# A change to a kernel

A Trainium2 kernel in Tile. Each change is traced through the code before it is run; then its result is given, and at the end why.

## The inputs

From the reference program:

~~~python
D_MODEL = 1024
BATCH = 1
SEQ = 256
DEPTH = 1
PLE_DIM = 256
RMS_EPS = 1e-6
A_HEAD_DIM = 64
A_HEADS = D_MODEL // 128
A_WIDTH = A_HEADS * A_HEAD_DIM
MOBA_BLOCK = 256
MOBA_TOPK = 3
Q_CHUNK = 16
REL_BUCKETS = 32
REL_MAX_EXACT = REL_BUCKETS // 2
REL_MAX_DIST = 128
B_HEAD_DIM = 64
B_HEADS = D_MODEL // 128
B_WIDTH = B_HEADS * B_HEAD_DIM
DECAY_RANK = 64
ICLR_RANK = 64
GN_EPS = 64e-5
A_COLS = 4 * A_WIDTH
RW_COLS = 4 * B_WIDTH + DECAY_RANK + ICLR_RANK
IN_COLS = A_COLS + RW_COLS + 2 * D_MODEL
DEPTH_2 = 2
MLA_HEADS = 4
QK_NOPE = 128
QK_ROPE = 64
V_HEAD = 128
Q_RANK = 384
KV_RANK = 256
ROPE_THETA = 10000.0
Q_BLOCK = 128
HG_HEADS = 4
HG_KEY = 128
HG_VAL = 128
HG_CHUNK = 64
MLA_WIDTH = MLA_HEADS * V_HEAD
HG_WIDTH = HG_HEADS * HG_VAL
HG_FDIM = HG_HEADS * HG_KEY
MIX_WIDTH = MLA_WIDTH + HG_WIDTH
IN_COLS_2 = Q_RANK + KV_RANK + QK_ROPE + 2 * HG_FDIM + 2 * HG_WIDTH
DENSE_FF = 2816
N_EXPERTS = 8
TOP_K = 2
EXPERT_FF = 3584
N_DENSE = (DEPTH_2 + 1) // 2
def setup_inputs(seed=0):
    out = dict(first_inputs(seed))
    for name, value in second_inputs(seed + 1).items():
        if name != "x":
            out[name + "_2"] = value
    return out
def setup_inputs(seed=0):
    import zlib
    import numpy as np
    out = dict(_drawn_inputs(seed))
    spreads = {}
    factors = {'ln_x_b': 2.746,
     'mix_norm_2': 3.002,
     'q_a_norm_2': 8.0,
     'kv_a_norm_2': 5.475,
     'hg_out_norm_2': 4.654,
     'ffn_norm_2': 8.0,
     'hg_lower_bounds_2': 3.458}
    for name, (base, spread) in spreads.items():
        noise = np.random.default_rng([zlib.crc32(name.encode()), seed]).standard_normal(out[name].shape)
        drawn = base * np.exp(spread * noise) if base else spread * noise
        out[name] = __import__('jax').numpy.asarray(drawn.astype(out[name].dtype))
    for name, factor in factors.items():
        out[name] = (out[name] * factor).astype(out[name].dtype)
    return out
~~~

## The kernel

This version passes the check below. Parts that the changes do not touch are left out, as marked.

~~~python
import functools
import math
from contextlib import ExitStack
import numpy as np
import concourse.bass as bass
import concourse.tile as tile
from concourse import mybir
from concourse._compat import with_exitstack
RANK = [0, 1, 5, 2, 6, 3, 7, 4]
FEW = 5
SLOTS = [128 if r < FEW else 64 for r in RANK]
def shape_constants():
# ... lines 13 to 15 left out
    ident = np.eye(128, dtype=f)
# ... lines 17 to 28 left out
    S, T = np.meshgrid(i, i, indexing="ij")
# ... lines 30 to 32 left out
    inv = (10000.0 ** (-np.arange(0, 64, 2) / 64.0)).astype(f)
# ... lines 34 to 51 left out
def layouts(inputs):
# ... lines 53 to 57 left out
    gu = np.stack([np.asarray(inputs[f"moe_w_{s}_2"])[0].reshape(8, 4, 2, 128, 7, 512) for s in ("gate", "up")], 1)
    out["moe_gu"] = np.ascontiguousarray(gu.transpose(0, 5, 2, 1, 4, 3, 6)).reshape(8, 7, 4, 2, 128, 1024)
    return out
def column_of(shapes, names):
    at, n = {}, 0
    for s in names:
        at[s] = n
# ... lines 65 to 73 left out
P, T = 128, 256
# ... lines 75 to 81 left out
EPS, EPSGN = 1e-6, 64e-5
class Builder:
    def __init__(self, ctx, tc, a):
        self.ctx, self.tc, self.nc, self.a = ctx, tc, tc.nc, a
        pool = lambda name, bufs, **k: ctx.enter_context(tc.tile_pool(name=name, bufs=bufs, **k))
        self.cp = pool("const", 1)
        self.wr = pool("weights", NR)
        self.ap = pool("acts", NA)
        self.sp = pool("small", 2)
        self.ps = pool("psum", 3, space=PSUM)
        self.dr = pool("scratch", 1, space=bass.MemoryType.DRAM)
        self.queue = []
        self.uid = 0
# ... lines 95 to 107 left out
    def half(self, s="h", n=64, dt=F32):
        t = self.ap.tile([P, 512], dt, tag="h", name=self.name(s), bufs=NH)
        return t.rearrange("p (i t) -> p i t", t=n)
    def small(self, n, s="s", bufs=None, dt=F32):
        return self.sp.tile([P, n], dt, tag=f"{s}{n}", name=self.name(s), bufs=bufs)
    def mm(self):
        return self.ps.tile([P, 512], F32, tag="mm", name=self.name("mm"))
    def sm(self):
        return self.ps.tile([P, 512], F32, tag="sm", name=self.name("sm"))
    def at(self):
        return self.ps.tile([P, 512], F32, tag="at", name=self.name("at"), bufs=2)
# ... lines 119 to 122 left out
    def after(self, line, gen, ahead=0):
# ... lines 124 to 126 left out
        return self.later(gen, ahead=ahead)
    def fill(self, n=1):
        for _ in range(n):
            for entry in list(self.queue):
                line, ahead = entry
# ... lines 132 to 147 left out
        for _ in gen:
            self.fill(per)
    def load_w(self, src, kc, n, spread=None, raw=None, ready=False):
# ... lines 151 to 165 left out
    def wsrc(self, w, r0, kc, c0, n):
        return w[r0:r0 + P * kc, c0:c0 + n].rearrange("(k p) n -> p k n", p=P)
    def pass3(self, out, wh, wl, xh, xl, first, last):
        mm = self.nc.tensor.matmul
        mm(out, wh, xh, start=first, stop=False)
        mm(out, wh, xl, start=False, stop=False)
        mm(out, wl, xh, start=False, stop=last)
    def span(self, x, kcs, w, c0, nts, bank, k0, kk, load=None, first=None, last=None):
        xh, xl = x
        gw = nts * P
        first = k0 == 0 if first is None else first
        last = k0 + kk == kcs if last is None else last
# ... lines 178 to 203 left out
    def dense_late(self, x, kcs, w, n, evac, wait=3, order=(0, 1)):
        half = kcs // 2
# ... lines 206 to 222 left out
    def dense_tok(self, x, kcs, w, c0, dst, rt):
        xh, xl = x
        mm = self.nc.tensor.matmul
        outs = [self.mm() for _ in range(2)]
        for k0 in range(0, kcs, 2):
            wh, wl = self.load_w(self.wsrc(w, k0 * P, 2, c0, 512), 2, 512)
# ... lines 229 to 239 left out
    def setup(self):
# ... lines 241 to 251 left out
        self.ident = cp.tile([P, P], F32, name="ident")
# ... lines 253 to 264 left out
        for i, (parts, _) in enumerate(groups):
# ... lines 266 to 269 left out
    def spread(self, inv, heads, width, bank=None):
# ... lines 271 to 283 left out
    def head_inv(self, sq, heads, width, scale, bias, newton=True, floor=None):
# ... lines 285 to 294 left out
        inv = self.small(16, "inv")[:, :2 * heads]
# ... lines 296 to 319 left out
    def split(self, parts, gain=None, s="x"):
        nc = self.nc
        hs, ls = [], []
        k0 = 0
# ... lines 324 to 354 left out
    ps = B.at()
    for _ in range(n):
        B.nc.tensor.matmul(ps[:, :r.shape[-1]], l, r, start=True, stop=True)
def warm(B, x, func):
    w = B.small(2, "warm")
    B.nc.scalar.activation(w[0:1, 0:1], x, AF.Square)
    B.nc.scalar.activation(w[0:1, 1:2], w[0:1, 0:1], func)
class Norm:
    def __init__(self, B, nfeat, s="rstd"):
        self.B, self.nfeat, self.s, self.acc = B, nfeat, s, [None] * len(nfeat)
    def add(self, x, i=0):
        B, nc = self.B, self.B.nc
# ... lines 367 to 375 left out
        B, nc, m, s = self.B, self.B.nc, len(self.nfeat), self.s
# ... lines 377 to 388 left out
class Normed:
    def __init__(self, B, X, gain):
        self.B, self.X, self.gain = B, X, gain
        self.h, self.l = [], []
        self.norm = Norm(B, [1024])
        self.x = (lambda k: self.h[k // 4][:, k % 4, :]), (lambda k: self.l[k // 4][:, k % 4, :])
    def pair(self, k0):
        return self.X[k0 // 4][:, k0 % 4:k0 % 4 + 2, :]
    def split(self, k0):
        B, nc = self.B, self.B.nc
# ... lines 399 to 416 left out
        B.nc.scalar.activation(t, y, AF.Tanh, scale=0.5)
        B.nc.vector.scalar_tensor_tensor(y, t, 1.0, y, op0=ALU.add, op1=ALU.mult)
AT1 = 300
KAPPA = math.exp(-0.5)
def residual_in(B):
    X = [B.act4("X"), B.act4("X")]
    def loads():
# ... lines 424 to 432 left out
    B.blk64, B.anti, B.llmask = t[:, 0:128], t[:, 128:256], t[:, 256:384]
    B.eye64 = t[:, 384:448]
    B.tm = [t[:, 448 + 64 * i:512 + 64 * i] for i in range(6)]
    B.tmt = [t2[:, i, :] for i in range(6)]
    B.ups = B.half("ups", 512)[:, 0, :]
# ... lines 438 to 446 left out
    ps = B.at()
# ... lines 448 to 451 left out
    B.strips = d
    yield
def attention(B, q, k, va, y):
    nc = B.nc
    for h in range(8):
        if h % 2 == 0:
            hank = B.half("hank", 256)
            d = B.strips
            src = bass.AP(tensor=d.tensor, offset=d.offset + h * 384, ap=[[1, 128], [384, 2], [1, 256]])
            nc.sync.dma_start(hank, src)
        hs = slice(64 * (h % 2), 64 * (h % 2) + 64)
        yield from softmax_pv(B, [(q[hs, h // 2, :], k[hs, h // 2, :])], (B.anti, hank[:, h % 2, :]),
                              [va[:, j, h * 64:(h + 1) * 64] for j in range(2)], hs, y[hs, h // 2, :], None)
def softmax_pv(B, qk, bias, vs, rows, out, causal, scale=1.0, bank=None):
    nc = B.nc
    bank = bank or B.at
    ps = bank()
# ... lines 469 to 494 left out
    pt = bank()
# ... lines 496 to 507 left out
def rwkv(B, R, K, V, wd, Y):
    nc, v = B.nc, B.v1
    mm = nc.tensor.matmul
# ... lines 511 to 530 left out
    inv = B.head_inv(sq, 8, 64, 1.0, None, floor=1e-24)
    yield
    for b, ps in enumerate(B.spread(inv, 8, 64)):
# ... lines 534 to 541 left out
    nc.scalar.activation(e1, cs, AF.Exp, scale=-KAPPA)
    nc.vector.tensor_sub(sig, cs, sig)
    e3 = sig
    nc.scalar.activation(e3, sig, AF.Exp, scale=-KAPPA)
    e2 = cs
    nc.scalar.activation(e2, cs, AF.Exp, scale=KAPPA)
# ... lines 548 to 574 left out
        ps = B.sm().rearrange("p (a t) -> p a t", t=T)
# ... lines 576 to 586 left out
        ps = B.sm().rearrange("p (a t) -> p a t", t=T)
# ... lines 588 to 591 left out
    inv = B.head_inv(sqt, 8, 64, 1.0 / 64, EPSGN)
    yield
    for b, ps in enumerate(B.spread(inv, 8, 64)):
# ... lines 595 to 600 left out
def rwkv_core(B, ar, bk, V, e1, Y):
    nc = B.nc
    mm = nc.tensor.matmul
# ... lines 604 to 612 left out
        ps = i8(B.sm())
# ... lines 614 to 616 left out
        ps = i8(B.sm())
# ... lines 618 to 642 left out
        ps = i8(B.sm())
# ... lines 644 to 669 left out
    X, W, G, N0, RW = (B.half(s) for s in ("X", "W", "G", "N0", "RW"))
# ... lines 671 to 673 left out
    ps = each(lambda o, i, h: mm(o, Tt[rows(h), i, :], X[rows(h), i, :], start=True, stop=True))
# ... lines 675 to 682 left out
    ps = each(lambda o, i, h: mm(o, W[rows(h), i, :], LM(i, h)[rows(h), 0:64], start=True, stop=True))
# ... lines 684 to 686 left out
    S = {1: iv(N0, 0)}
    for c in range(1, 3):
        ps = B.sm()[:, :P].rearrange("p (h t) -> p h t", t=64)
# ... lines 690 to 704 left out
def block1(B, start):
    nc, a, v = B.nc, B.a, B.v1
    w_in = a["w_in"][0]
    X, loads = residual_in(B)
# ... lines 709 to 727 left out
    wd = B.small(T, "wd", bufs=1)
# ... lines 729 to 745 left out
    B.later(rwkv(B, cr, ck, cv, wd, yb), ahead=AHEAD)
# ... lines 747 to 770 left out
        nc.scalar.activation(g, g, AF.Tanh, scale=0.5)
# ... lines 772 to 775 left out
        nc.vector.scalar_tensor_tensor(o, o, 1.0, ps, op0=ALU.add, op1=ALU.mult)
    def second(nt, n, ps):
        o = gb[nt // 4][:, nt % 4:nt % 4 + n, :]
        nc.vector.scalar_tensor_tensor(o, o, 1.0, ps, op0=ALU.add, op1=ALU.mult)
# ... lines 780 to 790 left out
    copy = lambda dst, s=1.0: (lambda nt, n, ps: nc.scalar.activation(dst[nt // 4][:, nt % 4:nt % 4 + n, :], ps, AF.Copy,
                                                                      scale=s))
    B.later(start)
    B.run(B.dense(ms, 8, a["w_out"][0], 0, 1024, copy(y, 0.25)))
    _, r = B.rstds([(y, 1024)], "rstd")[0]
    X, loads = residual_in(B)
    for _ in loads:
# ... lines 798 to 803 left out
    for kc in range(8):
# ... lines 805 to 808 left out
    hs = B.split(X, s="h")
    nxt = Normed(B, X, lambda k: B.v2("mix_norm_2", k))
    def ple(nt, n, ps):
        t = B.half("t", T)[:, :n, :]
        nc.scalar.activation(t, ps, AF.Tanh, scale=0.5)
# ... lines 814 to 823 left out
def start2(B):
# ... lines 825 to 827 left out
    B.swap, B.causal, rc = t[:, 0:128], t[:, 128:256], t[:, 896:898]
    B.hmask = [t[:, 256 + 128 * i:384 + 128 * i] for i in range(5)]
    lb = cp.tile([P, 8], F32, name="lb")
    B.lb, B.omlb = lb[:, 0:4], lb[:, 4:8]
    l0 = B.half("lbs", 512)[:, 0, 0:16]
    x0, x1 = B.v2("hg_lower_bounds_2", 0, 4), B.v2("hg_lower_bounds_2", 4, 4)
# ... lines 834 to 848 left out
    nc.sync.dma_start(pi_, bass.AP(tensor=pos.tensor, offset=pos.offset, ap=[[0, P], [1, T]]))
# ... lines 850 to 872 left out
    warm(B, B.cos[0:1, 0:1], AF.Sqrt)
def rope(B, x):
    nc = B.nc
    n = x.shape[1]
    ps = B.at()[:, :n * T].rearrange("p (n t) -> p n t", t=T)
    tmp = B.half("ropet", T)[:, :n, :]
    nc.tensor.matmul(ps, B.swap, x, start=True, stop=True)
# ... lines 880 to 882 left out
def hgrn_scores(B, l, q, z, A0, A1):
    nc = B.nc
    mm, V = nc.tensor.matmul, nc.vector
    k, g = B.tmp4("k"), B.tmp4("g")
    nc.scalar.activation(k, z, AF.Sigmoid, scale=-1.0)
# ... lines 888 to 891 left out
    if l:
        for h in range(4):
            V.tensor_scalar(z[:, h], z[:, h], B.omlb[:, h:h + 1], B.lb[:, h:h + 1], op0=ALU.mult, op1=ALU.add)
            nc.scalar.activation(k[:, h], k[:, h], AF.Copy, scale=B.omlb[:, h:h + 1])
# ... lines 896 to 899 left out
    for j in range(2):
        ps = B.sm().rearrange("p (h t) -> p h t", h=4)
        for h in range(4):
            mm(ps[:, h, :], tile(k, j)[:, h], tile(q, j)[:, h], start=True, stop=True)
        V.tensor_mul(dst[j], ps, B.ident[:, None, :].to_broadcast([P, 4, P]))
# ... lines 905 to 910 left out
    for lv in range(8):
        m = 1 << lv
        if lv == 7:
            ps = B.sm().rearrange("p (h t) -> p h t", h=4)
            for h in range(4):
                mm(ps[:, h, :], ke[:, h, 0:P], qe[:, h, P:], start=True, stop=True)
            nc.scalar.copy(A0[:, :, P:], ps)
            yield
            break
        ps = B.sm().rearrange("p (j h t) -> p j h t", j=2, h=4)
# ... lines 921 to 934 left out
        nxt = B.half("et", 512)[:, 0, :512 // m]
        V.tensor_mul(nxt, two[:, :, 0], two[:, :, 1])
        et = nxt
        yield
        for j in range(2):
# ... lines 940 to 944 left out
            else:
                for n in range(0, P, 2 * m):
                    nc.scalar.copy(dst[j][n:n + m, :, n + m:n + 2 * m], ps[n:n + m, j, :, :m])
        yield
def hgrn_out(B, l, A0, A1, iv, out):
    nc = B.nc
    mm = nc.tensor.matmul
    sq = B.tmp4("osq")
    for pair in range(2):
        s = slice(2 * pair, 2 * pair + 2)
        ps = B.sm().rearrange("p (h t) -> p h t", h=2)
# ... lines 956 to 962 left out
    inv = B.head_inv(sq, 4, 128, 1.0 / 128, EPS)
    yield
    for pair, ps in enumerate(B.spread(inv, 4, 128)):
        s = slice(2 * pair, 2 * pair + 2)
        nc.vector.tensor_mul(out[:, s], out[:, s], ps)
    yield
def mixer(B, l, X, N, done, ahead=lambda: None):
    nc, a, v = B.nc, B.a, B.v2
    mm = nc.tensor.matmul
# ... lines 972 to 978 left out
    A0, A1 = B.act("A0").rearrange("p (h t) -> p h t", h=4), B.half("A1", 128)
# ... lines 980 to 983 left out
    line = B.later(hgrn_scores(B, l, hq, hf, A0, A1), ahead=HAHEAD)
    cq, ckv = B.act4("cq"), B.act4("ckv")
    B.run(B.dense(xs, 8, w, 0, 384, plain(cq)), PER)
    def load_kv(k0, kk):
        def spread(r3, hi_, lo_):
            m = kk * 384
            h3, l3 = (t[:, :m].rearrange("p (k n) -> p k n", k=kk) for t in (hi_, lo_))
            for d, n, s in ((0, 320, 0), (320, 64, 256)):
                nc.scalar.copy(h3[:, :, d:d + n], r3[:, :, s:s + n])
                nc.vector.tensor_sub(l3[:, :, d:d + n], r3[:, :, s:s + n], h3[:, :, d:d + n].bitcast(F32))
            return h3, l3
        return B.load_w(B.wsrc(w, k0 * P, kk, 384, 320), kk, 320, spread)
    B.run(B.dense(xs, 8, w, 384, 384, plain(ckv), step=384, load=load_kv), PER)
    kpe = ckv[:, 2, :]
    cqs = B.split([cq[:, 0:3]], lambda k: v("q_a_norm_2", l * 3 + k), "cq")
    cks = B.split([ckv[:, 0:2]], lambda k: v("kv_a_norm_2", l * 2 + k), "ck")
    (_, rq), (rkt, rk) = B.rstds([([cq[:, 0:3]], 384), ([ckv[:, 0:2]], 256)], "rq")
    rope(B, ckv[:, 2:3, :])
    qn, qpe = B.act4("qn"), B.half("qpe", T)
    def load_q(k0, kk):
        def spread(r3, hi_, lo_):
            r4 = r3[:, 0, :].rearrange("p (h n) -> p h n", n=192)
            for s0, s1, d0 in ((0, 128, 0), (128, 192, 512)):
                h3, l3 = (t[:, d0:d0 + 4 * (s1 - s0)].rearrange("p (h n) -> p h n", h=4) for t in (hi_, lo_))
                nc.scalar.copy(h3, r4[:, :, s0:s1])
                nc.vector.tensor_sub(l3, r4[:, :, s0:s1], h3.bitcast(F32))
            return hi_[:, None, :768], lo_[:, None, :768]
        return B.load_w(B.wsrc(a["w_q_b_2"][l], k0 * P, 1, 0, 768), 1, 768, spread)
# ... lines 1012 to 1021 left out
    wkv = [B.load_w(B.wsrc(a["w_kv_b_2"][l], k * P, 1, 0, 1024), 1, 1024) for k in range(2)]
    xh, xl = cks
    banks = B.banks(4)
    for k in range(2):
        hv, lv = (x[:, 0, :] for x in wkv[k])
        for h in range(4):
            c = slice(h * 256, h * 256 + 128)
            B.pass3(banks[h // 2][:, h % 2, :], hv[:, c], lv[:, c], xh(k), xl(k), k == 0 and h % 2 == 0, k == 1 and h % 2 == 1)
# ... lines 1030 to 1032 left out
    outs = [B.mm() for _ in range(2)]
    for k in range(2):
        hv, lv = (x[:, 0, :].rearrange("p (h n) -> p h n", n=256)[:, :, 128:256] for x in wkv[k])
        for tt in range(2):
            ts = slice(tt * P, tt * P + P)
            mm(outs[tt], xh(k)[:, ts], hv, start=k == 0, stop=False)
            mm(outs[tt], xh(k)[:, ts], lv, start=False, stop=False)
            mm(outs[tt], xl(k)[:, ts], hv, start=False, stop=k == 1)
    for i in range(2):
        nc.scalar.activation(vt[:, i, :], outs[i], AF.Copy, scale=rkt[:, i:i + 1])
    B.fill(PER)
    B.run(B.dense(cqs, 3, None, 0, 768, qout, step=768, load=load_q), PER)
    ao = B.act4("ao")
    def head(h):
        hs = slice(64 * (h % 2), 64 * (h % 2) + 64)
        return softmax_pv(B, [(qn[:, h, :], kn[:, h, :]), (qpe[hs, h // 2, :], kpe[hs, :])], None,
                          [vt[:, j, h * P:(h + 1) * P] for j in range(2)], slice(0, P), ao[:, h, :], B.causal,
                          192 ** -0.5, (B.at, B.sm)[h // 2])
    def heads():
        yield from together(*(head(h) for h in range(4)))
        if l:
            warm(B, ao[0:1, 3, 0:1], AF.Sqrt)
    B.later(heads(), ahead=AHEAD)
    oh, ol = B.act4("oh", F32R), B.act4("ol", F32R)
    def gate(nt, n, ps):
        while line:
            B.fill()
        s = slice(nt, nt + n)
# ... lines 1061 to 1063 left out
        nc.scalar.copy(oh[:, s], ro[:, s])
        nc.vector.tensor_sub(ol[:, s], ro[:, s], oh[:, s].bitcast(F32))
    B.run(B.dense(xs, 8, w, 2240, 512, gate), PER)
    ahead()
    B.drain()
    rh, rl = (lambda k: oh[:, k, :]), (lambda k: ol[:, k, :])
    ah, al = B.split([ao], s="o")
    ahead()
    os_ = (lambda k: ah(k) if k < 4 else rh(k - 4)), (lambda k: al(k) if k < 4 else rl(k - 4))
    B.run(B.dense_late(os_, 8, a["w_out_2"][l], 1024, residual(B, X, done), order=(1, 0)))
def residual(B, X, done=None):
    def f(nt, n, ps):
        x = X[nt // 4][:, nt % 4:nt % 4 + n, :]
        B.nc.vector.tensor_add(x, ps, x)
        if done:
            done(nt)
    return f
def ffn(B, X, N, done):
    nc, a, v = B.nc, B.a, B.v2
    xs = N.x
    N.finish()
    r = N.r
    FF = 2816
    hh = [B.act4("hh", F32R) for _ in range(6)]
    hl = [B.act4("hl", F32R) for _ in range(6)]
    for g0 in range(0, FF, 256):
        G = B.half("G", T)
        def gate(nt, n, ps, G=G):
            nc.vector.tensor_mul(G, ps, B.bc(r, n))
            nc.scalar.activation(G, G, AF.Silu)
        def up(nt, n, ps, G=G, g=g0 // 256):
            t = B.half("t", T)
            nc.vector.tensor_mul(t, ps, B.bc(r, n))
            nc.vector.tensor_mul(t, t, G)
            s = slice(2 * (g % 2), 2 * (g % 2) + 2)
            nc.scalar.copy(hh[g // 2][:, s, :], t)
            nc.vector.tensor_sub(hl[g // 2][:, s, :], t, hh[g // 2][:, s, :].bitcast(F32))
        B.run(B.dense(xs, 8, a["dense_w_gate_2"][0], g0, 256, gate))
        B.run(B.dense(xs, 8, a["dense_w_up_2"][0], g0, 256, up))
    warm(B, hh[5][0:1, 1, 0:1].bitcast(F32), AF.Sqrt)
    hid = (lambda k: hh[k // 4][:, k % 4, :]), (lambda k: hl[k // 4][:, k % 4, :])
    B.run(B.dense(hid, 22, a["dense_w_down_2"][0], 0, 1024, residual(B, X, done)))
# ... lines 1106 to 1147 stand in the diff
            self.tiles[e, key] = functools.partial(self.B.load_w, src, kc, w, raw=raw, ready=True)
    def split(self, n=1):
        for _ in range(n):
            key = self.keys.pop(0)
            parts = self.tiles[key]()
            self.tiles[key] = lambda parts=parts: parts
    def get(self, key):
        while key not in self.tiles:
            self.fetch()
        while key in self.keys:
            self.split()
        return self.tiles.pop(key)()
class Router:
    def __init__(self, B, X):
        nc, a = B.nc, B.a
        self.B, self.X = B, X
        c3, c3r = B.half("c3", 512)[:, 0, :416], B.half("c3r", 256, F32R)[:, 0, :]
        nc.sync.dma_start(c3, a["c3"])
        self.iota, self.iota2 = c3[:, 128:256], c3[:, 256:384]
        self.tie, self.eid, self.ranks, self.slots = (c3[:, 384 + 8 * i:392 + 8 * i] for i in range(4))
        self.before, self.each = (c3r[:, s:s + P] for s in (0, 128))
        nc.vector.tensor_copy(self.before, c3[:, 0:128])
        nc.vector.tensor_copy(self.each, B.ones)
        rw = B.small(64, "rw", bufs=1)
        nc.sync.dma_start(rw.rearrange("p (k e) -> p k e", e=E), a["moe_router_2"][0].rearrange("(k p) e -> p k e", p=P))
        r3 = rw.rearrange("p (k e) -> p k e", e=E)
        nc.vector.tensor_mul(r3, r3, B.v2("ffn_norm_2", 8, 8)[:, :, None].to_broadcast([P, 8, E]))
        self.rw = rw
        self.xt = self.ht = self.acc = None
        self.ss = B.small(8, "ss", bufs=1).rearrange("p (t k) -> p t k", t=2)
    def chunk(self, k0):
        B, nc = self.B, self.B.nc
        mm = nc.tensor.matmul
        if k0 == 0:
            self.ht = [[B.act("ht", F32R) for _ in range(2)] for _ in range(2)]
            self.acc = B.at()
        x = self.X[k0 // 4][:, k0 % 4:k0 % 4 + 2, :]
        for i in range(2):
            k = k0 + i
            for tt in range(2):
                ts = slice(tt * P, tt * P + P)
                mm(self.acc[:, tt * E:(tt + 1) * E], x[:, i, ts], self.rw[:, k * E:(k + 1) * E],
                   start=k == 0 and tt == 0, stop=k == 7 and tt == 1)
        pt = B.sm().rearrange("p (t i n) -> p t i n", t=2, i=2)
        for tt in range(2):
            for i in range(2):
                nc.tensor.transpose(pt[:, tt, i, :], x[:, i, tt * P:tt * P + P], B.ident)
        for tt in range(2):
            x = pt[:, tt].rearrange("p i n -> p (i n)")
            h, l = (y[:, k0 * P:(k0 + 2) * P] for y in self.ht[tt])
            nc.scalar.copy(h, x)
            nc.vector.tensor_sub(l, x, h.bitcast(F32))
        for tt in range(2):
            x = pt[:, tt].rearrange("p i n -> p (i n)")
            sq = B.half("sq", 512)[:, 0, :T]
            nc.scalar.activation(sq, x, AF.Square, accum_out=self.ss[:, tt, k0 // 2:k0 // 2 + 1])
    def finish(self):
        B, nc = self.B, self.B.nc
        mm, V = nc.tensor.matmul, nc.vector
        h = self.ht[1][0]
        busy(B, h[:, 896:1024], h[:, 512:1024], BUSY)
        W = B.small(192, "route", bufs=1)
        self.gates, self.gates0 = (B.small(32, s, bufs=1).rearrange("p (t e g) -> p t e g", t=2, g=2)
                                   for s in ("gates", "gates0"))
        t3 = lambda i: W[:, 16 * i:16 * i + 16].rearrange("p (t e) -> p t e", e=E)
        L, idx, key, oh1, oh2, L2, g1, pos, p1 = (t3(i) for i in range(9))
# ... lines 1214 to 1216 left out
        b8 = lambda x: x[:, :, None].to_broadcast([P, 2, E])
        V.tensor_copy(idx, self.iota[:, None, 0:E].to_broadcast([P, 2, E]))
        V.tensor_scalar(idx, idx, -100.0, None, op0=ALU.add)
        V.tensor_copy(L, self.acc[:, 0:16].rearrange("p (t e) -> p t e", e=E))
        def first(l, m, oh):
            V.tensor_reduce(m, l, axis=AX.X, op=ALU.max)
            V.tensor_tensor(key, l, b8(m), op=ALU.is_equal)
            V.tensor_mul(key, idx, key)
            V.tensor_reduce(i1, key, axis=AX.X, op=ALU.min)
# ... lines 1226 to 1230 left out
        mask = mr.rearrange("p (t e) -> p t e", e=E)
        V.tensor_add(mask, oh1, oh2)
        pr = B.sm()
        p3 = pr[:, :16].rearrange("p (t e) -> p t e", e=E)
        mm(pr[:, :16], self.before, mr, start=True, stop=False)
        mm(p3[:, 1], self.each, mr[:, 0:E], start=False, stop=False)
        mm(pr[:, 16:24], self.each, mr[:, 0:E], start=False, stop=False)
        mm(pr[:, 16:24], self.each, mr[:, E:2 * E], start=False, stop=True)
# ... lines 1239 to 1243 left out
        big = O[:, 64:128].rearrange("p (q e) -> p q e", e=E)
        self.sel = sel = O[:, 128:192].rearrange("p (q e) -> p q e", e=E)
        prod = B.half("prod", 512)[:, 0, :128].rearrange("p (t q e) -> p t q e", t=2, e=E)
        rows = lambda x: x[:, None, :].to_broadcast([P, E, E])
        cols = lambda x: x[:, :, None].to_broadcast([P, E, E])
# ... lines 1249 to 1256 left out
        self.pos0, self.pos = pos, O[:, 192:208].rearrange("p (t e) -> p t e", e=E)
# ... lines 1258 to 1260 left out
        who = B.small(8, "who", bufs=1, dt=I32)
        V.tensor_copy(who, idf)
        self.who = who
        def gating():
            rt = B.small(2, "rstdt")
            V.tensor_reduce(rt, self.ss, axis=AX.X, op=ALU.add)
            nc.scalar.activation(rt, rt, AF.Sqrt, bias=B.eps6, scale=1.0 / 1024)
            V.reciprocal(rt, rt)
            V.tensor_copy(self.gates[:, :, :, 1], rt[:, :, None].to_broadcast([P, 2, E]))
            V.tensor_copy(self.gates0[:, :, :, 1], rt[:, :, None].to_broadcast([P, 2, E]))
# ... lines 1271 to 1282 left out
            V.tensor_tensor(big, cols(self.slots), sel, op=ALU.mult)
# ... lines 1284 to 1289 left out
    def residual(self):
        B = self.B
        self.xt = [B.act("xt") for _ in range(2)]
        for x, (h, l) in zip(self.xt, self.ht):
            B.nc.vector.tensor_add(x, h.bitcast(F32), l.bitcast(F32))
def dispatch(B, R, pair, pos, gates, slots, out):
    nc = B.nc
    mm = nc.tensor.matmul
    D = B.half("D", 512, F32R)[:, 0, :].rearrange("p (t s) -> p t s", t=2)
    for tt in range(2):
        for j in range(2):
            nc.vector.tensor_scalar(D[:, tt, j * P:(j + 1) * P], R.iota if slots[2 * pair + j] == P else R.iota2,
                                    pos[:, tt, 2 * pair + j:2 * pair + j + 1], None, op0=ALU.is_equal)
    if R.gating:
        R.gating()
        R.gating = None
    place = lambda: (B.tmp, B.raw)[pair % 2]("xh", F32R)
    xh = [[place().rearrange("p (k s) -> p k s", s=T) for _ in range(2)] for _ in range(2)]
    out["xh"] = xh
    for k2 in range(4):
        ps = (B.at if pair == 0 and k2 > 1 else B.sm)().rearrange("p (k s) -> p k s", s=T)
        for i in range(2):
            k = k2 * 2 + i
            for tt in range(2):
                for half in range(2):
                    mm(ps[:, i, :], R.ht[tt][half][:, k * P:(k + 1) * P], D[:, tt, :], start=tt + i + half == 0,
                       stop=tt + i + half == 3)
        for i in range(2):
            k = k2 * 2 + i
            g = B.v2("ffn_norm_2", 8 + k)
            h, l = (xh[half][k // 4][:, k % 4, :] for half in range(2))
            nc.scalar.activation(h, ps[:, i, :], AF.Copy, scale=g)
            few = [slots[2 * pair + j] < P for j in range(2)]
            if not any(few):
                nc.vector.scalar_tensor_tensor(l, ps[:, i, :], g, h.bitcast(F32), op0=ALU.mult, op1=ALU.subtract)
                continue
            for j in range(2):
                s = slice(j * P + 64 * few[j], (j + 1) * P)
                to = h if few[j] else l
                nc.vector.scalar_tensor_tensor(to[:, s], ps[:, i, s], g, h[:, s].bitcast(F32), op0=ALU.mult,
                                               op1=ALU.subtract)
        yield
    pg = B.sm()
    for j in range(2):
        for tt in range(2):
            mm(pg[:, 2 * j:2 * j + 2], D[:, tt, j * P:(j + 1) * P].bitcast(F32), gates[:, tt, 2 * pair + j, :],
               start=tt == 0 and j == 0, stop=tt == 1 and j == 1)
    sg = B.small(4, "sg", bufs=3)
    nc.vector.tensor_copy(sg, pg[:, 0:4])
    out["sg"] = sg
    yield
    pt = B.sm()
    for j in range(2):
        for tt in range(2):
            nc.tensor.transpose(pt[:, j * T + tt * P:j * T + (tt + 1) * P], D[:, tt, j * P:(j + 1) * P].bitcast(F32), B.ident)
    DT = B.half("DT", 512, F32R)[:, 0, :].rearrange("p (e t) -> p e t", e=2)
# ... lines 1346 to 1463 stand in the diff
    DT, sg = S["DT"], S["sg"][:, 2 * j:2 * j + 1]
    yh, yl = B.tmp("yh", F32R), B.tmp("yl", F32R)
    for n in range(2):
        s = slice(n * 512, n * 512 + 512)
        nc.scalar.activation(yh[:, s], dn[n], AF.Copy, scale=sg)
        nc.vector.scalar_tensor_tensor(yl[:, s], dn[n], sg, yh[:, s].bitcast(F32), op0=ALU.mult, op1=ALU.subtract)
    yield
    for n in range(2):
        for tt in range(2):
            s = slice(n * 512, n * 512 + 512)
            ps = B.sm()
            mm(ps, DT[:, j, tt * P:(tt + 1) * P], yh[:, s], start=True, stop=False)
            mm(ps, DT[:, j, tt * P:(tt + 1) * P], yl[:, s], start=False, stop=True)
            nc.vector.tensor_add(R.xt[tt][:, s], R.xt[tt][:, s], ps)
            if last is not None:
                last.part(tt, n)
    yield
class Finish:
    def __init__(self, B, xt, gain):
        self.B, self.xt, self.gain = B, xt, gain
        self.o = [B.act("o") for _ in range(2)]
        self.ss = B.small(4, "fss", bufs=1)
    def part(self, tt, n):
        B, nc = self.B, self.B.nc
        s = slice(n * 512, n * 512 + 512)
        ss, o = self.ss[:, 2 * tt:2 * tt + 2], self.o[tt]
        sq = B.half("fsq", 512)[:, 0, :]
        nc.scalar.activation(sq, self.xt[tt][:, s], AF.Square, accum_out=ss[:, n:n + 1])
        if n == 0:
            return
        nc.vector.tensor_mul(o[:, :512], self.xt[tt][:, :512], self.gain[:, :512])
        nc.vector.tensor_add(ss[:, 0:1], ss[:, 0:1], ss[:, 1:2])
        nc.scalar.activation(ss[:, 0:1], ss[:, 0:1], AF.Sqrt, bias=B.eps6, scale=1.0 / 1024)
        nc.vector.reciprocal(ss[:, 0:1], ss[:, 0:1])
        nc.scalar.activation(o[:, :512], o[:, :512], AF.Copy, scale=ss[:, 0:1])
# ... lines 1499 to 1530 stand in the diff
    R.finish()
    def gain():
        g, f = B.raw("gfin"), a["final_norm_2"]
        nc.sync.dma_start(g, bass.AP(tensor=f.tensor, offset=f.offset, ap=[[0, P], [1, 1024]]))
        return g
    for q in range(1, E):
        ahead.who[q] = nc.values_load(R.who[0:1, q:q + 1], engines=(mybir.EngineType.SP,), min_val=0, max_val=E - 1,
                                      skip_runtime_bounds_check_because="the sum of a one-hot row times 0 .. 7")
    experts(B, R, R.pos, R.gates, SLOTS, gain, ahead)
    most = nc.values_load(R.most[0:1, 0:1], min_val=0, max_val=256)
    with B.tc.If(most > 0):
        pos2 = B.small(16, "pos2", bufs=1).rearrange("p (t e) -> p t e", e=E)
        nc.vector.tensor_sub(pos2, R.pos0, R.cap[:, None, :].to_broadcast([P, 2, E]))
        experts(B, R, pos2, R.gates0, [P] * E, gain, Ahead(B, [B.act] * 10))
def program(B):
    B.setup()
    X, n0 = block1(B, start2(B))
    nf = Normed(B, X, lambda k: B.v2("ffn_norm_2", k))
    mixer(B, 0, X, n0, done=nf.chunk)
    n1 = Normed(B, X, lambda k: B.v2("mix_norm_2", 8 + k))
    ffn(B, X, nf, n1.chunk)
    pre = Ahead(B, slots=SLOTS)
    steps = iter((lambda: pre.fetch(PRE[0], B.act), lambda: (pre.fetch(PRE[1], B.act), pre.fetch(PRE[2], B.tmp))))
    R = Router(B, X)
    mixer(B, 1, X, n1, R.chunk, lambda: next(steps)())
    pre.fetch(PRE[3], B.raw)
    pre.split(PRE[4])
    pre.fetch(PRE[4])
    pre.fetch(PRE[5], B.act)
    moe(B, R, pre)
@with_exitstack
def kernel_body(ctx: ExitStack, tc: tile.TileContext, a):
    B = Builder(ctx, tc, a)
    program(B)
_OUTS = [((1, 256, 1024), "float32")]
def kernel(**inputs):
# ... lines 1567 to 1569 left out
    from concourse import mybir as _mybir
    from concourse.bass_utils import run_bass_kernel_spmd as _run
# ... lines 1572 to 1584 left out
~~~

## The check

Each version is built for the chip and then run in the instruction-level simulator with its race detector on. The run must end, and the outputs must be finite and agree with the reference within bounds. A version can fail by a data race, a semaphore race, a deadlock, NaN or inf, wrong values, a read of memory that it has not written, or a refusal by the build. The simulator fills memory that was never written with NaN and refuses most reads of bytes that still belong to an earlier tile. Tile gives a tile its slot at its first write; tiles of one tag take their slots in the order in which the code first writes them, while other ready work may be reordered; a deadlock over slots is found when the kernel is built. The race detector takes semaphore waits and drains, with what follows from them, as order. Queue order serves between TensorE's matmuls and transposes, except in the row-tile case below; on another engine it does not order a compute instruction's write after an earlier compute instruction's read, whatever the distance. It also counts as data races, when nothing orders them, two engines on one PSUM bank and 32-partition quadrant, reads included; two matmuls from different row tiles of one tiling mode into one bank and quadrant; and two Pool instructions in which different Q7 cores both read or both write the same 16 partitions, the cores being counted from each operand's start partition. A wait on an engine's compute instruction covers its earlier compute instructions. Most reads of SBUF or PSUM bytes last written under another tensor's name are refused, padding included.

## Change 1, to the kernel above

~~~diff
--- before.py
+++ after.py
@@ -1106,42 +1106,44 @@
 E, FF, CAP = 8, 3584, 128
 BUSY = 8
 PRE = 10, 8, 2, 4, 4, 6
-WHOLE = 1, 3, 5
-def expert_loads(B, e, who=None):
+BLOCKS = 7
+WHOLE = 1, 2
+DOWNS = (), (), (0,), (1, 2, 3)
+def expert_loads(B, who):
     a = B.a
-    if who is None:
-        gu, wd = a["moe_gu"][e], a["moe_w_down_2"][0, e]
-    else:
-        gu, wd = a["moe_gu"][bass.ds(who, 1)][0], a["moe_w_down_2"][0][bass.ds(who, 1)][0]
-    for g in range(8):
-        if g < 7:
-            for k0 in range(0, 8, 2):
-                for i, key in enumerate("gu"):
-                    yield (key, g, k0), gu[g, k0 // 2, i].rearrange("p (k n) -> p k n", k=2), 2, 512
-        if g == 7 and e == E - 1:
-            for n in range(2):
-                for k in (0, 2):
-                    yield ("d", 6, n, k), B.wsrc(wd, 6 * 512 + k * P, 2, n * 512, 512), 2, 512
-        elif g:
-            for k in range(4):
-                yield ("d", g - 1, k), B.wsrc(wd, (g - 1) * 512 + k * P, 1, 0, 1024), 1, 1024
+    gate_up, down = a["moe_gu"], a["moe_w_down_2"][0]
+    of = lambda w, e: w[e] if who[e] is None else w[bass.ds(who[e], 1)][0]
+    def downs(i, k):
+        e, g = divmod(i, BLOCKS)
+        yield i + 1, e, ("d", g, k), B.wsrc(of(down, e), g * 512 + k * P, 1, 0, 1024), 1, 1024
+    last = E * BLOCKS - 1
+    for i in range(last + 1):
+        e, g = divmod(i, BLOCKS)
+        for k in range(4):
+            for j, key in enumerate("gu"):
+                yield i, e, (key, g, 2 * k), of(gate_up, e)[g, k, j].rearrange("p (k n) -> p k n", k=2), 2, 512
+            for kd in DOWNS[k] if i else ():
+                yield from downs(i - 1, kd)
+    for n in range(2):
+        for k in (0, 2):
+            yield last + 1, e, ("d", g, n, k), B.wsrc(of(down, e), g * 512 + k * P, 2, n * 512, 512), 2, 512
 class Ahead:
     def __init__(self, B, ring=(), slots=None):
         self.B, self.slots = B, slots
         self.who = [None] * E
-        self.loads = ((e, load) for e in range(E) for load in expert_loads(B, e, self.who[e]))
+        self.loads = expert_loads(B, self.who)
         self.keys, self.tiles, self.ring = [], {}, list(ring)
     def fetch(self, n=1, place=None):
         for _ in range(n):
-            e, (key, src, kc, w) = next(self.loads)
+            i, e, key, src, kc, w = next(self.loads)
             at = place or self.ring.pop(0)
-            while e and not place and at != self.B.act:
+            while i >= BLOCKS and not place and at != self.B.act:
                 at = self.ring.pop(0)
             self.ring.append(at)
             raw = at("ring")[:, :WT]
             view = raw.rearrange("p (k n) -> p k n", k=kc)
             self.B.nc.sync.dma_start(view, src)
-            if self.slots and self.slots[e] < P and key[0] == "d" and key[1] in WHOLE:
+            if self.slots and self.slots[e] < P and key[0] == "d" and key[2] in WHOLE:
                 self.tiles[e, key] = lambda view=view: view
                 continue
             self.keys.append((e, key))
@@ -1346,118 +1348,105 @@
     nc.vector.tensor_copy(DT, pt.rearrange("p (e t) -> p e t", e=2))
     out["DT"] = DT
     yield
-def expert_few(B, e, S, dn, ahead):
-    nc = B.nc
-    mm = nc.tensor.matmul
-    j = e % 2
-    X = lambda k: S["xh"][0][k // 4][:, k % 4, j * P:(j + 1) * P]
-    inv = S["sg"][:, 2 * j + 1:2 * j + 2]
-    get = lambda key: ahead.get((e, key))
-    def down(g, hid):
-        for k in range(4):
-            w = get(("d", g, k))
-            if g in WHOLE:
-                for n in range(2):
-                    mm(dn[n][0:64, :], hid[:, k, :], w[:, 0, n * 512:n * 512 + 512], start=False, stop=False)
-                continue
-            wh, wl = w
-            f, l = g == 0 and k == 0, g == 6 and k == 3
-            for n in range(2):
-                c = slice(n * 512, n * 512 + 512)
-                mm(dn[n], hid[:, k, :], wh[:, 0, c], start=f, stop=False)
-                mm(dn[n], hid[:, k, :], wl[:, 0, c], start=False, stop=l)
-    prev = None
-    for g in range(7):
-        G, U = B.mm(), B.mm()
-        for k0 in range(0, 8, 2):
-            gh, gl = get(("g", g, k0))
-            uh, ul = get(("u", g, k0))
-            for k in range(2):
-                f, l = k0 + k == 0, k0 + k == 7
-                x = X(k0 + k)
-                mm(G, x, gh[:, k, :], start=f, stop=False)
-                mm(G, x, gl[:, k, :], start=False, stop=l)
-                mm(U, x, uh[:, k, :], start=f, stop=False)
-                mm(U, x, ul[:, k, :], start=False, stop=l)
-        gs, us = B.half("hs", 512)[:, 0, :], B.half("hu", 512)[:, 0, :]
-        nc.scalar.activation(gs, G, AF.Copy, scale=inv)
-        nc.scalar.activation(us, U, AF.Copy, scale=inv)
-        if prev is not None:
-            down(g - 1, prev)
+class Block:
+    def __init__(self, B, e, g, S, ahead):
+        self.B, self.e, self.g = B, e, g
+        self.j = e % 2
+        self.xh, self.inv = S["xh"], S["sg"][:, 2 * self.j + 1:2 * self.j + 2]
+        self.get = lambda *key: ahead.get((e, key))
+        self.G, self.U = B.mm(), B.mm()
+    def x(self, half, k):
+        return self.xh[half][k // 4][:, k % 4, self.j * P:(self.j + 1) * P]
+    def gate_up(self, k0):
+        mm = self.B.nc.tensor.matmul
+        G, U = self.G, self.U
+        gh, gl = self.get("g", self.g, k0)
+        uh, ul = self.get("u", self.g, k0)
+        for k in range(2):
+            f, l = k0 + k == 0, k0 + k == 7
+            x0, x1 = self.x(0, k0 + k), self.x(1, k0 + k)
+            mm(G, x0, gh[:, k, :], start=f, stop=False)
+            mm(G, x0, gl[:, k, :], start=False, stop=False)
+            mm(U, x0, uh[:, k, :], start=f, stop=False)
+            mm(U, x0, ul[:, k, :], start=False, stop=False)
+            mm(G, x1, gh[:, k, :], start=False, stop=l)
+            mm(U, x1, uh[:, k, :], start=False, stop=l)
+    def evict(self):
+        nc, s = self.B.nc, self.B.half("hs", 512)[:, 0, :]
+        nc.scalar.activation(s, self.G, AF.Silu, scale=self.inv)
+        nc.vector.scalar_tensor_tensor(s, self.U, self.inv, s, op0=ALU.mult, op1=ALU.mult)
+        self.s = s
+    def features(self):
+        B, nc = self.B, self.B.nc
+        pt = B.sm()
+        for i in range(4):
+            nc.tensor.transpose(pt[:, i * P:(i + 1) * P], self.s[:, i * P:(i + 1) * P], B.ident)
+        self.hh, self.hl = B.half("hh", P, F32R), B.half("hl", P, F32R)
+        p4 = pt.rearrange("p (k s) -> p k s", s=P)
+        nc.scalar.copy(self.hh, p4)
+        nc.vector.tensor_sub(self.hl, p4, self.hh.bitcast(F32))
+    def down(self, dn, k):
+        mm = self.B.nc.tensor.matmul
+        wh, wl = self.get("d", self.g, k)
+        f, l = self.g == 0 and k == 0, self.g == BLOCKS - 1 and k == 3
+        for n in range(2):
+            c = slice(n * 512, n * 512 + 512)
+            mm(dn[n], self.hh[:, k, :], wh[:, 0, c], start=f, stop=False)
+            mm(dn[n], self.hh[:, k, :], wl[:, 0, c], start=False, stop=False)
+            mm(dn[n], self.hl[:, k, :], wh[:, 0, c], start=False, stop=l)
+    def down_last(self, dn):
+        mm = self.B.nc.tensor.matmul
+        for n in range(2):
+            for k0 in (0, 2):
+                wh, wl = self.get("d", self.g, n, k0)
+                for i in range(2):
+                    mm(dn[n], self.hh[:, k0 + i, :], wh[:, i, :], start=False, stop=False)
+                    mm(dn[n], self.hl[:, k0 + i, :], wh[:, i, :], start=False, stop=False)
+                    mm(dn[n], self.hh[:, k0 + i, :], wl[:, i, :], start=False, stop=k0 + i == 3)
+class BlockFew(Block):
+    def gate_up(self, k0):
+        mm = self.B.nc.tensor.matmul
+        G, U = self.G, self.U
+        gh, gl = self.get("g", self.g, k0)
+        uh, ul = self.get("u", self.g, k0)
+        for k in range(2):
+            f, l = k0 + k == 0, k0 + k == 7
+            x = self.x(0, k0 + k)
+            mm(G, x, gh[:, k, :], start=f, stop=False)
+            mm(G, x, gl[:, k, :], start=False, stop=l)
+            mm(U, x, uh[:, k, :], start=f, stop=False)
+            mm(U, x, ul[:, k, :], start=False, stop=l)
+    def evict(self):
+        nc = self.B.nc
+        self.s = [self.B.half(s, 512)[:, 0, :] for s in ("hs", "hu")]
+        for s, ps in zip(self.s, (self.G, self.U)):
+            nc.scalar.activation(s, ps, AF.Copy, scale=self.inv)
+    def features(self):
+        B, nc = self.B, self.B.nc
         f = B.half("hf", 512)[:, 0, :].rearrange("p (a k s) -> p a k s", a=2, s=64)
-        for a, x in enumerate((gs, us)):
+        for a, x in enumerate(self.s):
             pt = B.sm()
             for i in range(4):
                 nc.tensor.transpose(pt[:, i * P:(i + 1) * P], x[:, i * P:(i + 1) * P], B.ident)
             nc.vector.tensor_reduce(f[:, a], pt.rearrange("p (k c s) -> p k s c", c=2, s=64), axis=AX.X, op=ALU.add)
         nc.scalar.activation(f[:, 0], f[:, 0], AF.Silu)
         nc.vector.tensor_mul(f[:, 0], f[:, 0], f[:, 1])
-        prev = f[:, 0]
-        if g not in WHOLE:
-            prev = B.half("hh", P, F32R)
-            nc.scalar.copy(prev[:, :, 0:64], f[:, 0])
-            nc.vector.tensor_sub(prev[:, :, 64:128], f[:, 0], prev[:, :, 0:64].bitcast(F32))
-        yield
-    down(6, prev)
-def expert(B, e, S, dn, ahead):
-    nc = B.nc
-    mm = nc.tensor.matmul
-    j = e % 2
-    xh = S["xh"]
-    X = lambda half, k: xh[half][k // 4][:, k % 4, j * P:(j + 1) * P]
-    inv = S["sg"][:, 2 * j + 1:2 * j + 2]
-    get = lambda key: ahead.get((e, key))
-    def down(g, hid):
-        hh, hl = hid
-        if g == 6 and e == E - 1:
-            for n in range(2):
-                for k0 in (0, 2):
-                    wh, wl = get(("d", g, n, k0))
-                    for i in range(2):
-                        mm(dn[n], hh[:, k0 + i, :], wh[:, i, :], start=False, stop=False)
-                        mm(dn[n], hl[:, k0 + i, :], wh[:, i, :], start=False, stop=False)
-                        mm(dn[n], hh[:, k0 + i, :], wl[:, i, :], start=False, stop=k0 + i == 3)
-            return
-        for k in range(4):
-            wh, wl = get(("d", g, k))
-            f, l = g == 0 and k == 0, g == 6 and k == 3
-            for n in range(2):
-                c = slice(n * 512, n * 512 + 512)
-                mm(dn[n], hh[:, k, :], wh[:, 0, c], start=f, stop=False)
-                mm(dn[n], hh[:, k, :], wl[:, 0, c], start=False, stop=False)
-                mm(dn[n], hl[:, k, :], wh[:, 0, c], start=False, stop=l)
-    prev = None
-    for g in range(7):
-        G, U = B.mm(), B.mm()
-        for k0 in range(0, 8, 2):
-            gh, gl = get(("g", g, k0))
-            uh, ul = get(("u", g, k0))
-            for k in range(2):
-                f, l = k0 + k == 0, k0 + k == 7
-                x0, x1 = X(0, k0 + k), X(1, k0 + k)
-                mm(G, x0, gh[:, k, :], start=f, stop=False)
-                mm(G, x0, gl[:, k, :], start=False, stop=False)
-                mm(U, x0, uh[:, k, :], start=f, stop=False)
-                mm(U, x0, ul[:, k, :], start=False, stop=False)
-                mm(G, x1, gh[:, k, :], start=False, stop=l)
-                mm(U, x1, uh[:, k, :], start=False, stop=l)
-        s = B.half("hs", 512)[:, 0, :]
-        nc.scalar.activation(s, G, AF.Silu, scale=inv)
-        nc.vector.scalar_tensor_tensor(s, U, inv, s, op0=ALU.mult, op1=ALU.mult)
-        if e == E - 1 and g == 6:
-            warm(B, s[0:1, 0:1], AF.Sqrt)
-        if prev is not None:
-            down(g - 1, prev)
-        pt = B.sm()
-        for i in range(4):
-            nc.tensor.transpose(pt[:, i * P:(i + 1) * P], s[:, i * P:(i + 1) * P], B.ident)
-        hh, hl = B.half("hh", 512, F32R)[:, 0, :], B.half("hl", 512, F32R)[:, 0, :]
-        nc.scalar.copy(hh, pt)
-        nc.vector.tensor_sub(hl, pt, hh.bitcast(F32))
-        v4 = lambda x: x.rearrange("p (k s) -> p k s", s=P)
-        prev = v4(hh), v4(hl)
-        yield
-    down(6, prev)
+        self.f = f[:, 0]
+        self.hh = B.half("hh", P, F32R)[:, :2, :]
+        split = self.f[:, 0:4:3, :]
+        nc.scalar.copy(self.hh[:, :, 0:64], split)
+        nc.vector.tensor_sub(self.hh[:, :, 64:128], split, self.hh[:, :, 0:64].bitcast(F32))
+    def down(self, dn, k):
+        mm = self.B.nc.tensor.matmul
+        w = self.get("d", self.g, k)
+        f, l = self.g == 0 and k == 0, self.g == BLOCKS - 1 and k == 3
+        for n in range(2):
+            c = slice(n * 512, n * 512 + 512)
+            if k in WHOLE:
+                mm(dn[n][0:64, :], self.f[:, k, :], w[:, 0, c], start=False, stop=False)
+            else:
+                mm(dn[n], self.hh[:, k // 3, :], w[0][:, 0, c], start=f, stop=False)
+                mm(dn[n], self.hh[:, k // 3, :], w[1][:, 0, c], start=False, stop=l)
 def combine(B, R, j, S, dn, last=None):
     nc = B.nc
     mm = nc.tensor.matmul
@@ -1499,32 +1488,48 @@
         nc.vector.scalar_tensor_tensor(o[:, s], self.xt[tt][:, s], ss[:, 0:1], self.gain[:, s], op0=ALU.mult, op1=ALU.mult)
         (nc.scalar if tt else nc.sync).dma_start(B.a["out"][0, tt * P:(tt + 1) * P, :], o)
 def experts(B, R, pos, gates, slots, gain, ahead):
-    S = {}
+    S, nxt = {}, None
     coming = dispatch(B, R, 0, pos, gates, slots, S)
     for _ in range(5):
         next(coming)
-    left = None
-    for e in range(E):
-        nxt = {}
-        if e % 2 and e + 1 < E:
+    prev = left = None
+    for i in range(E * BLOCKS):
+        e, g = divmod(i, BLOCKS)
+        if g == 0 and e and e % 2 == 0:
+            S = nxt
+        if g == 0 and e % 2 and e + 1 < E:
+            nxt = {}
             coming = dispatch(B, R, e // 2 + 1, pos, gates, slots, nxt)
-        dn = [B.at() for _ in range(2)]
-        for g, _ in enumerate((expert if slots[e] == P else expert_few)(B, e, S, dn, ahead)):
-            if g == 0 and left is not None:
-                next(left, None)
-            if e == 0 and g == 4 and R.xt is None:
-                R.residual()
-            if g >= 1 and coming is not None:
-                next(coming, None)
-        left = combine(B, R, e % 2, S, dn, Finish(B, R.xt, gain()) if e == E - 1 else None)
-        next(left)
-        if coming is not None:
-            for _ in coming:
-                pass
-            coming = None
-            if e % 2:
-                S = nxt
-    for _ in left:
+        b = (Block if slots[e] == P else BlockFew)(B, e, g, S, ahead)
+        for k in range(4):
+            b.gate_up(2 * k)
+            if k == 0 and prev is not None:
+                prev.features()
+            if k == 1 and g == 1:
+                if left is not None:
+                    for _ in left:
+                        pass
+                dn = [B.at() for _ in range(2)]
+            if k == 3:
+                b.evict()
+            if prev is not None:
+                if k == 2 and prev.g == 0:
+                    prev.dn = dn
+                for kd in DOWNS[k]:
+                    prev.down(prev.dn, kd)
+        if e == 0 and g == 4 and R.xt is None:
+            R.residual()
+        if coming is not None and (e or g):
+            next(coming, None)
+        if prev is not None and prev.g == BLOCKS - 1:
+            left = combine(B, R, prev.j, prev.S, dn)
+            next(left)
+        b.S, b.dn = S, None if g == 0 else dn
+        prev = b
+    warm(B, prev.s[0:1, 0:1], AF.Sqrt)
+    prev.features()
+    prev.down_last(dn)
+    for _ in combine(B, R, prev.j, S, dn, Finish(B, R.xt, gain())):
         pass
 def moe(B, R, ahead):
     nc, a = B.nc, B.a
~~~

### Trace

**Step 1. The hunks, in order.**
- Hunk 1: `WHOLE` changes from block indices (1, 3, 5) to k indices (1, 2). `expert_loads` becomes one generator over i = 0..55, with the down loads of block i-1 placed by `DOWNS`. `fetch` tests `i >= BLOCKS` and `key[2] in WHOLE`. It touches the ring tiles and `Ahead.tiles`.
- Hunk 2: `expert` and `expert_few` become `Block` and `BlockFew`. They use PSUM tags `mm` (G, U), `sm` (pt) and `at` (dn), and SBUF tag `h` (hs, hu, hf, hh, hl).
- Hunk 3: `experts` becomes one pipelined loop. `features` of block i-1 follows `gate_up(0)` of block i. `dn` is taken at g == 1, k == 1, and `combine` finishes inside the next expert.

**Step 2. Load order against get order.** Block i loads g0,u0 | g2,u2 | g4,u4,d(i-1,0) | g6,u6,d(i-1,1..3). The loop calls `gate_up(2*k)` and then `prev.down` for `DOWNS[k]`, which is the same order. `downs` yields `("d", g, k)` and `down` asks `get("d", self.g, k)`. The tail yields `("d", 6, n, k)` for e = 7, which `down_last` consumes. `RANK[7]` = 4 gives `SLOTS[7]` = 128, so e = 7 is a `Block`, `prev.s[0:1, 0:1]` indexes an access pattern, and the four-part keys never reach the `WHOLE` test. `SLOTS` is [128,128,64,128,64,128,64,128].

**Step 3. `who[e]`, read lazily.** The prefetch takes 10+8+2+4+4+6 = 34 loads before `ahead.who[q]` is set. Block 0 has 8 loads and later blocks have 12, so 34 ends two loads into block 3, all in expert 0. Expert 1's loads are generated inside `experts`, after the `values_load` loop. Down loads use `of(down, e)` with e from `divmod(i - 1)`, which is the owning expert.

**Step 4. The ring filter.** `downs(i-1)` yields index i. Previously expert 0's d(6) loads had e = 0 and could take any place. Now they have index 7 and take `B.act` only. That is narrower: non-act entries are popped one block earlier, and 24 act entries remain in the ring.

**Step 5. `dn` binding.**
- At i = 1, k == 1 creates `dn`, k == 2 sets `prev.dn = dn`, and `down(dn, 0)` has `start=True`.
- At i = 0, `b.S, b.dn = S, None if g == 0 else dn` does not evaluate `dn`.
- At i = 7 (e = 1, g = 0), prev is (0, 6) with the old `dn`, and its k = 3 carries `stop`. `combine(..., prev.S, dn)` follows with `dn` still the old one.
- At i = 8, k == 1 drains `left` before the new `dn`.

Tag `at` has two slots. Old `dn` is read by the first part of `combine` on ScalarE and VectorE, and of the matmuls those reads need only earlier ones. The new `dn`'s first write therefore waits on work that does not depend on it.

**Step 6. `at` in dispatch.** Pair 0 uses `B.at` at k2 = 2, 3. Both are evacuated within the first five `next` calls, before any `dn` exists. Later pairs use `sm` only.

**Step 7. `mm` slots: three, two per block.** Block i+1's G takes the free slot. Its U needs G(i) released by `evict(i)`, which was traced at k == 3 of block i and takes its PSUM data from that block's matmuls. By its data, `evict` depends on no `features` or `down`. It does need an `h` slot, which step 11 takes up. TensorE stalls briefly with no cycle.

**Step 8. Dispatch progress.** The generator yields six times: four for k2, one for sg, one for DT.
- Pair 0: five calls up front, and the sixth at the end of i = 1 (`e or g` true). DT is needed at the end of i = 7.
- Pair 1: created at i = 7 and stepped at the ends of i = 7..13, seven calls. It is complete before `S = nxt` at i = 14.
- An exhausted generator returns None.
- At i = 14, `combine` for expert 1 uses `prev.S`, the old dict, with j = 1.
- `R.residual()` at i = 4 precedes `combine`'s first add into `R.xt` at i = 8.

**Step 9. `sg` and `xh` lifetimes.** `sg` has `bufs=3`. Pair p's copy is last read at the first block of pair p+1, so at most two are live. `xh` of pair 1 is written from the end of i = 7 rather than after g = 1, one block earlier, in `B.raw`. Does a ring tile still hold a raw slot then? Ring tiles in raw or tmp belong to index < 7 and are consumed by the end of i = 6, by step 4. At i = 21, pair 2 asks for four `tmp` tiles. `yh`, `yl` of expert 2 take two more just after, and are released at i = 22. The old order had `yh`, `yl` live until after g = 0 and `xh` after g = 1, so there the two were not live together. However, the old code at the end of e = 3 already took `yh`, `yl` with pair 2's four `xh` live, and the count there is six. The definitions of `tmp`, `raw`, `load_w` and NH are left out.

**Step 10. `BlockFew` arithmetic.** `self.f` is [P, 4, 64]. `0:4:3` picks k = 0, 3, shape [P, 2, 64], into `hh[:, :2, :]` of a [P, 4, 128] view. `k // 3` gives 0 and 1. Both 64-column halves are written before the matmul reads them. For k = 1, 2 the load is whole (`key[2] in WHOLE`, slots < 128), and `w[:, 0, c]` is the fp32 view against fp32 `f[:, k, :]`, 128×64, into `dn[n][0:64]`.

Are the bits set when the k = 1 matmul arrives? k = 0 of g = 0 is split, writes all 128 partitions with `start=True`, and covers all 512 columns. The Trainium skill's page "PSUM — Partial Sum Buffer" states that a matmul without `first_mm` adds where the bit is set. So rows 0:64 accumulate, and rows 64:128 keep the low parts. The group ends with k = 3 of g = 6, a full-width matmul with `stop=l`. In the `If` branch `Ahead` has `slots=None`, so every load is split, and `experts` gets `[P] * E`, so every block is a `Block`.

The 64-column matmul and its 128-column neighbours share row tile 0, so TensorE queue order covers them.

**Step 11. `h` slots.** Live across a block boundary are `s` (or hs, hu), then hh and hl (f and hh for `BlockFew`) until k == 3 of the next block, then the next `s` from `evict`, plus D, two DTs and `c3`, which dispatch reads through `R.iota`. Before, `s`, the previous hh, hl and the new hh, hl could all be requested together. In written order the peak is now `s`, hh, hl, or f, hh, hs, hu for `BlockFew`. For `BlockFew` that is one more than the old gs, us, prev.

**Step 12. `Block.features`.** `B.half("hh", P, F32R)` is [P, 4, 128] and `p4` has the same shape. ScalarE reads `pt` and writes `hh`. VectorE reads `pt` and `hh`, so it waits on ScalarE and the two never meet on the bank. The pt transposes wait on `evict`. `sm` users, namely pt, combine's four `ps` and dispatch, are each read straight after being written.

**Step 13. Tail.** After i = 55, d(7,5) is done, and `features` and `down_last` add block 6 with `start=False` onto a started `dn`. `combine` runs fully with `Finish`. `left` from i = 49 was drained at i = 50. Every expert is combined once.

**Step 14. Weighing.** No printed line gives a fault. The riskiest new access is the fp32 matmul into `dn[n][0:64, :]` in every `BlockFew` block. It is closed by `start=f` on the full-width k = 0 matmul of g = 0. The remaining risk is a slot deadlock in `tmp`, `raw` or the weight pool from the earlier dispatch, whose sizes are left out. The forecast is a pass.

Verdict before the run: it passes the check (chance of passing: 77 in 100).

### Result

The version passed the check. It also gave the right result on a Trainium2 chip.

## Why change 1 passed

A near version read memory that it had not written, or went out of bounds:

~~~text
RuntimeError: Attempt to read data for psum tensor at_2007_11993 (id: 372) accessed memory that's potentially conflicting with
  - at_1697_10819 (line 118, id: 340)
~~~

From that version to this one:

~~~diff
--- before.py
+++ after.py
@@ -1108,5 +1108,5 @@
 PRE = 10, 8, 2, 4, 4, 6
 BLOCKS = 7
-WHOLE = 0, 2
+WHOLE = 1, 2
 DOWNS = (), (), (0,), (1, 2, 3)
 def expert_loads(B, who):
@@ -1434,11 +1434,11 @@
         self.f = f[:, 0]
         self.hh = B.half("hh", P, F32R)[:, :2, :]
-        odd = self.f[:, 1:4:2, :]
-        nc.scalar.copy(self.hh[:, :, 0:64], odd)
-        nc.vector.tensor_sub(self.hh[:, :, 64:128], odd, self.hh[:, :, 0:64].bitcast(F32))
+        split = self.f[:, 0:4:3, :]
+        nc.scalar.copy(self.hh[:, :, 0:64], split)
+        nc.vector.tensor_sub(self.hh[:, :, 64:128], split, self.hh[:, :, 0:64].bitcast(F32))
     def down(self, dn, k):
         mm = self.B.nc.tensor.matmul
         w = self.get("d", self.g, k)
-        f, l = self.g == 0 and k == 1, self.g == BLOCKS - 1 and k == 3
+        f, l = self.g == 0 and k == 0, self.g == BLOCKS - 1 and k == 3
         for n in range(2):
             c = slice(n * 512, n * 512 + 512)
@@ -1446,6 +1446,6 @@
                 mm(dn[n][0:64, :], self.f[:, k, :], w[:, 0, c], start=False, stop=False)
             else:
-                mm(dn[n], self.hh[:, k // 2, :], w[0][:, 0, c], start=f, stop=False)
-                mm(dn[n], self.hh[:, k // 2, :], w[1][:, 0, c], start=False, stop=l)
+                mm(dn[n], self.hh[:, k // 3, :], w[0][:, 0, c], start=f, stop=False)
+                mm(dn[n], self.hh[:, k // 3, :], w[1][:, 0, c], start=False, stop=l)
 def combine(B, R, j, S, dn, last=None):
     nc = B.nc
@@ -1494,7 +1494,4 @@
         next(coming)
     prev = left = None
-    def down(k):
-        if prev is not None:
-            prev.down(prev.dn, k)
     for i in range(E * BLOCKS):
         e, g = divmod(i, BLOCKS)
~~~

The riskiest place is the few-slot down projection, where `mm(dn[n][0:64, :], self.f[:, k, :], w[:, 0, c], start=False, stop=False)` covers only half of a fresh `at` tile. The Trainium skill's page "PSUM — Partial Sum Buffer" gives the rule: a matmul without `first_mm` adds where the written-bit is set and overwrites where it is clear. An add reads the destination, and the simulator refuses that read where the bytes still belong to an earlier tile.

Here `WHOLE = 1, 2` makes k = 0 a split step. `DOWNS` issues it first, and `f = self.g == 0 and k == 0` puts `start=True` on a matmul over all 128 partitions and 512 columns. Every later matmul adds onto this expert's own data.

In the near version `WHOLE = 0, 2` made k = 0 the 64-row matmul with `start=False`, and the start came only at `k == 1`. The first access to the new `dn` was therefore an add where the slot's previous tile had left the bits set. This matches the message: `at_2007_11993` was read while conflicting with `at_1697_10819`. The two are likely expert 2's `dn` and the earlier `dn` in that slot; the message does not name the instruction. The earlier kernel was protected the same way, since block 0 was not in `WHOLE = 1, 3, 5`.

The trace in hindsight. Step 10 decided it: the full-width `start=True` matmul at g = 0, k = 0 precedes every `dn[n][0:64, :]` add.

Step 3 is right in "ends two loads into block 3". `PRE` has six entries, and `program` fetches `PRE[4]` as well as splitting it. The fetches are 10+8+2+4+4+6 = 34; blocks 0 to 2 hold 8+12+12 = 32, so that figure stands. Step 4 is false in "one block earlier": the filter still begins at expert 1's first gate load, and only the four d(6) loads of expert 0 moved behind it, so it begins after 80 loads instead of 84.

Step 4's "24 act entries" rests on `place` being stored in the ring (10+8+6). Steps 7, 9 and 11 rested on left-out `tmp`, `raw`, `load_w` and NH. The build settles the slot-deadlock doubt of steps 9 and 14.

To carry over. When a change reorders an accumulation group or mixes partial-row and full-width matmuls into one fresh PSUM tile that no memset has set to 0.0, check that every matmul that adds comes after a `start=True` matmul into that tile that covers the partitions it adds to.
